# A change to a kernel

A Trainium2 kernel in raw Bass. Each change is traced through the code before it is run; then its result is given, and at the end why.

## The inputs

From the reference program:

~~~python
D_MODEL = 2048
BATCH = 1
SEQ = 1024
DEPTH = 1
DEC_BATCH = 1
DEC_SEQ = 64
PAST_LEN = 256
CHUNK = 64
E_POOL = 1024
N_POOL_GROUPS = 4
POOL_GROUP = E_POOL // N_POOL_GROUPS
POOL_WINDOWS = (2, 4, 8, 16)
POOL_BUF = max(POOL_WINDOWS) - 1
E_CONV = 1024
CONV_WIDTH = 3
CONV_BUF = CONV_WIDTH - 1
SPLIT_SIZES = (E_POOL, E_POOL, E_CONV, E_CONV, E_CONV, E_CONV, D_MODEL, D_MODEL)
IN_COLS = sum(SPLIT_SIZES)
SPLIT_IDX = tuple(int(i) for i in np.cumsum(SPLIT_SIZES)[:-1])
EPS = 1e-6
kernel_name = 'hybrid_pool_shortconv_gated_stream_step'
_drawn_inputs = setup_inputs
def setup_inputs(seed: int = 0) -> dict:
    key = jax.random.key(seed)
    ks = jax.random.split(key, 14)
    f32 = jnp.float32
    return {
        'x_prompt': jax.random.normal(ks[0], (BATCH, SEQ, D_MODEL), f32),
        'x_sample': jax.random.normal(ks[1], (DEC_BATCH, DEC_SEQ, D_MODEL), f32),
        'state_pool': jax.random.normal(ks[2], (DEPTH, DEC_BATCH, POOL_BUF, E_POOL), f32),
        'state_conv': jax.random.normal(ks[3], (DEPTH, DEC_BATCH, CONV_BUF, E_CONV), f32),
        'norm_g': 1.0 + 0.02 * jax.random.normal(ks[4], (DEPTH, D_MODEL), f32),
        'w_in': jax.random.normal(ks[5], (DEPTH, D_MODEL, IN_COLS), f32) * D_MODEL ** -0.5,
        'b_gate': 0.02 * jax.random.normal(ks[6], (DEPTH, 2 * D_MODEL), f32),
        'w_pool_mix': jax.random.normal(ks[7], (DEPTH, N_POOL_GROUPS, POOL_GROUP, POOL_GROUP), f32) * POOL_GROUP ** -0.5,
        'pool_scale': 1.0 + 0.02 * jax.random.normal(ks[8], (DEPTH, E_POOL), f32),
        'w_conv': jax.random.normal(ks[9], (DEPTH, CONV_WIDTH, E_CONV), f32) * CONV_WIDTH ** -0.5,
        'w_proj_pool': jax.random.normal(ks[10], (DEPTH, E_POOL, D_MODEL), f32) * E_POOL ** -0.5,
        'w_proj_conv': jax.random.normal(ks[11], (DEPTH, E_CONV, D_MODEL), f32) * E_CONV ** -0.5,
        'w_out': jax.random.normal(ks[12], (DEPTH, D_MODEL, D_MODEL), f32) * D_MODEL ** -0.5,
        'final_norm_g': 1.0 + 0.02 * jax.random.normal(ks[13], (D_MODEL,), f32),
    }
def setup_inputs(seed=0):
    import zlib
    import numpy as np
    out = dict(_drawn_inputs(seed))
    spreads = {}
    factors = {}
    for name, (base, spread) in spreads.items():
        noise = np.random.default_rng([zlib.crc32(name.encode()), seed]).standard_normal(out[name].shape)
        drawn = base * np.exp(spread * noise) if base else spread * noise
        out[name] = __import__('jax').numpy.asarray(drawn.astype(out[name].dtype))
    for name, factor in factors.items():
        out[name] = (out[name] * factor).astype(out[name].dtype)
    return out
~~~

## The kernel

This version passes the check below. Parts that the changes do not touch are left out, as marked.

~~~python
from contextlib import ExitStack
import concourse.bass as bass
from concourse import mybir
F32 = mybir.dt.float32
F32R = mybir.dt.float32r
ALU = mybir.AluOpType
ACT = mybir.ActivationFunctionType
P = 128
EPS = 1e-6
WINDOWS = (2, 4, 8, 16)
def bass_hybrid_stream_step(nc, x_prompt, x_sample, state_pool, state_conv, norm_g, w_in, b_gate,
                            w_pool_mix, pool_scale, w_conv, w_proj_pool, w_proj_conv, w_out,
                            final_norm_g, y_prompt, y_sample, new_pool_prompt, new_conv_prompt,
                            new_pool_sample, new_conv_sample):
    _, SEQ, D = x_prompt.shape
    DEC = x_sample.shape[1]
    E = w_proj_pool.shape[1]
    POOL_BUF = state_pool.shape[2]
    CONV_BUF = state_conv.shape[2]
    TAPS = w_conv.shape[1]
    GROUP = w_pool_mix.shape[2]
    HALO = POOL_BUF + CONV_BUF
    TOK = SEQ + DEC
    TH = TOK // 2
    HC = TH // 2
    A = 6 * P
    AH = A // 2
    B = TOK - A
    TT = -(-TOK // P)
    AT = A // P
    BT = -(-B // P)
    KD = D // P
    KE = E // P
    KQ = 4
    NG = E // GROUP
    R = 4
    assert KD == 4 * KQ and KE == 2 * KQ and NG == len(WINDOWS) and GROUP == 2 * P
    assert TH % 4 == 0 and TOK % P == DEC == BT * P - B
    NQ = 7
    TARGET = ((0, 0), (1, 1), (0, 1), (0, 1), (1, 1), (0, 0), (1, 0))
    XA, ZA, V, BG, CG, ZB, GA = (k * NG for k in range(7))
    GB = GA + 2 * NG
    ORDER, KIND = [], []
# ... lines 44 to 52 left out
    NOUT = D // (2 * P)
    H0, H1, YA, YB, M0, M1 = range(6)
    SIZES = (NIN, NIN, NOUT, NOUT, NOUT, NOUT)
    FIRST = [sum(SIZES[:ph]) for ph in range(7)]
    NP = FIRST[6]
    NS = NQ * NP
    CONV0 = 4 * NG
    GB0 = 8 * NG
    NB = D // P
    def phase(g):
        return max(ph for ph in range(6) if FIRST[ph] <= g)
    def is_partial(g):
        return phase(g) in (H1, M1)
# ... lines 66 to 76 left out
    def ring(g):
# ... lines 78 to 84 stand in the diff
    def is_kept(g):
        return g + 1 in (FIRST[H1], FIRST[M1])
    stored_after, n_stored = {}, [0, 0, 0]
    for g in range(FIRST[M1]):
        ph, j = phase(g), position(g)
# ... lines 90 to 94 left out
        stored_after[g] = n_stored[ring(g)]
    with ExitStack() as ctx:
        def sem(name):
            return ctx.enter_context(nc.semaphore(name))
        def tile(name, shape, dt=F32):
            return ctx.enter_context(nc.sbuf_tensor(name, [P, *shape], dt))
        OPS_B = NQ * KQ * 2 * TH * 4
        PB_B = 2 * TOK * 4
        XE_N = POOL_BUF + SEQ + POOL_BUF + DEC
        U_N = CONV_BUF + SEQ + CONV_BUF + DEC
        XE_B = -(-2 * XE_N * 4 // 32) * 32
        DS_B = 2 * 2 * HC * 4
        PB0 = OPS_B
        XE0 = PB0 + 3 * PB_B
        WS0 = XE0 + XE_B
        DS0 = WS0 + XE_B
# ... lines 111 to 115 left out
        def at(name, offset, shape, dt=F32):
            n = 4
            for k in shape:
                n *= k
            assert offset + n <= ARENA, name
            return nc.alloc_sbuf_tensor_at(name, [P, *shape], dt, offset=base + offset)
        ops = at("ops", 0, [NQ, KQ, 2, TH], F32R)
        ops_raw = [at(f"ops_raw{q}", q * KQ * 2 * TH * 4, [KQ, 2, TH]) for q in range(NQ)]
        pb = [at(f"pb{k}", PB0 + k * PB_B, [2, TOK]) for k in range(3)]
# ... lines 125 to 132 left out
        zb_sig = at("zb_sig", XE0, [2, TOK])
        cv = at("cv", WS0, [2, U_N - CONV_BUF])
# ... lines 135 to 144 stand in the diff
        vec_rows = at("vec_rows", TT * D * 4 + KE * TOK * 4 + D * 4, [P])
        state_rows = at("state_rows", TT * D * 4 + KE * TOK * 4 + D * 4 + P * 4, [E])
        h0raw = at("h0raw", PB0, [KE, TOK])
# ... lines 148 to 168 left out
        ident = tile("ident", [P])
        NVEC = 2 * KD + KE + TAPS * KE
        vec = tile("vec", [NVEC])
        state = tile("state", [KE, HALO])
# ... lines 173 to 181 left out
        part = nc.dram_tensor("part", (NIN, P, 2 * TOK), F32, kind="Internal").ap()
# ... lines 183 to 192 stand in the diff
        flat = [b[:, :, :].rearrange("p b n -> p (b n)") for b in ps]
# ... lines 194 to 211 left out
        def operand(ph):
            return (ops, ops_raw) if ph < M0 else (opm, opm_raw)
        V_B, V_S, V_W = 0, 2 * KD, 2 * KD + KE
# ... lines 215 to 221 left out
        def f32(a):
            return a.bitcast(F32)
        ident_made = sem("ident_made")
        const_set = sem("const_set")
        rows_landed = sem("rows_landed")
        setup_turned = sem("setup_turned")
        setup_copied = sem("setup_copied")
        g_landed = sem("g_landed")
        x_landed = [sem(f"x_landed{t}") for t in range(TT)]
# ... lines 231 to 233 left out
        x_scaled = sem("x_scaled")
        x_turned = sem("x_turned")
        h0_copied = sem("h0_copied")
        h1_copied = sem("h1_copied")
        h1_stored = sem("h1_stored")
        t_made = sem("t_made")
        raw_landed = [sem(f"raw_landed{k}") for k in range(3)]
        s_made = sem("s_made")
        w_hi = sem("w_hi")
        w_lo = sem("w_lo")
        product_done = sem("product_done")
        act_drained = sem("act_drained")
        dve_drained = sem("dve_drained")
        ops_hi = sem("ops_hi")
        ops_lo = sem("ops_lo")
        ops_landed = [sem(f"ops_landed{k}") for k in range(NQ)]
        tb_landed = sem("tb_landed")
        tb_made = sem("tb_made")
        tb_stored = sem("tb_stored")
        pb_landed = [sem(f"pb_landed{k}") for k in range(3)]
        pb_stored = [sem(f"pb_stored{k}") for k in range(3)]
# ... lines 255 to 266 left out
        ya_made = sem("ya_made")
# ... lines 268 to 274 left out
        yb_made = sem("yb_made")
# ... lines 276 to 279 left out
        merged = sem("merged")
# ... lines 281 to 305 left out
        def weights_of(g, h):
            ph, j = phase(g), position(g)
# ... lines 308 to 315 stand in the diff
            return raw_pair(2 * g + h)[:, :, c * P:(c + 1) * P]
# ... lines 317 to 332 left out
        def x_rows(t):
            return x_prompt[0, t * P:(t + 1) * P, :] if t < SEQ // P else x_sample[0]
        def y_rows(t):
            return y_prompt[0, t * P:(t + 1) * P, :] if t < SEQ // P else y_sample[0]
# ... lines 337 to 358 stand in the diff
            stored_before[g] = seen[ring(g)]
            seen[ring(g)] = stored_after[g]
# ... lines 361 to 365 left out
        def where(kind, i):
            return FIRST[H1] + [j for j in range(NIN) if KIND[j] == kind][i]
        def wait_product_drained(eng, s):
            if s in act_count:
                eng.wait_ge(act_drained, act_count[s])
            else:
                eng.wait_ge(dve_drained, dve_count[s])
        @block.sync
        def _(sp):
            def load_weights(m):
                if m >= 2 * NP + 2 * NB:
# ... lines 377 to 392 left out
            def load_partial(g):
# ... lines 394 to 410 left out
                else:
# ... lines 412 to 415 left out
                    own = FIRST[M0] + j - 1
                    sp.wait_ge(pb_stored[ring(own)], stored_after[own])
# ... lines 418 to 449 stand in the diff
                    sp.wait_ge(pb_stored[2], stored_before_gates)
# ... lines 451 to 472 left out
            def load_x_columns(j):
# ... lines 474 to 480 stand in the diff
                src = x_prompt[0, 0:A, j * 2 * P:(j + 1) * 2 * P].rearrange("(t p) c -> p t c", p=P)
                sp.dma_start(xcol[k][:, :, :], src).then_inc(xcol_landed[k], 16)
            def load_last_tokens(c):
                if c == 0:
                    for k in range(2):
                        sp.wait_ge(pb_stored[k], stored_before[FIRST[M0] + k])
# ... lines 487 to 493 stand in the diff
                sp.wait_ge(product_done, NS - NQ + 2)
                for t in range(BT):
                    sp.dma_start(res[0:rows(AT + t), t, :], x_rows(AT + t)).then_inc(res_landed, 16)
            def load_final(t):
                if t < 2:
                    for k in range(2):
                        sp.wait_ge(spilled[k], 16 * (NOUT // 2))
# ... lines 501 to 515 stand in the diff
            for s in range(NS):
                g, q = divmod(s, NQ)
# ... lines 518 to 526 left out
                if ph in (YA, YB) and q < 2:
                    load_gate((ph - YA) * NOUT + j, q)
                    if ph == YB:
# ... lines 530 to 541 stand in the diff
# ... lines 542 to 557 left out
        def _(pool):
# ... lines 559 to 571 left out
            for t in range(TT):
                r = rows(t)
                pool.wait_ge(var_made, t + 1)
                nc.gpsimd.tensor_tensor(rstd[0:r, t:t + 1], var[0:r, t:t + 1], power[0:r, t:t + 1], ALU.pow) \
                    .then_inc(rstd_made, 1)
# ... lines 577 to 588 stand in the diff
                        wait_product_drained(pool, NQ * g + q)
            def store_pair(g):
                ph, j, k = phase(g), position(g), ring(g)
                if is_kept(g):
                    return
                if ph == H0:
                    whole_pair(g)
                    pool.dma_start(part[j], out_tile(g)[:, :, :].rearrange("p c t -> p (c t)")).then_inc(pb_stored[k], 16)
                if ph == H1 and KIND[j] == "gate":
# ... lines 598 to 624 stand in the diff
                    pool.dma_start(part_m[j], out_tile(g)[:, :, :].rearrange("p c t -> p (c t)")) \
                        .then_inc(pb_stored[k], 16)
                if ph == M1:
                    pool.wait_ge(summed, 2 * j + 2)
                    pool.dma_start(spill[:, j * 2 * P:(j + 1) * 2 * P].rearrange("(t p) c -> p t c", p=P),
                                   xcol[j % 2][:, :, :]).then_inc(spilled[j % 2], 16)
            def store_states():
                pool.wait_ge(states_copied, 1)
                r = 0
                for dst in (new_pool_prompt, new_pool_sample, new_conv_prompt, new_conv_sample):
                    n = dst.shape[2]
                    pool.dma_start(dst[0, 0], so[r:r + n, :]).then_inc(states_stored, 16)
                    r += n
# ... lines 638 to 654 stand in the diff
# ... lines 655 to 663 left out
        def _(pe):
            def product(s):
# ... lines 666 to 669 left out
                if j == 0:
                    pe.wait_ge(ops_lo, NQ * ph + q + 1)
                if s == 0:
                    pe.wait_ge(h0_copied, TT)
                    pe.wait_ge(h1_copied, TT)
                elif q == 0 and g > 0:
                    wait_product_drained(pe, s - 2)
                elif q == 1 and g > 0:
                    wait_product_drained(pe, s - 2 if g == FIRST[M0] else s - 5)
# ... lines 679 to 693 left out
            def turn(t):
                r = rows(t)
# ... lines 696 to 702 stand in the diff
                    for k in range(KE):
                        mm = nc.tensor.transpose(flat[b][:, k * P:k * P + r],
                                                 xn[0:r, t, (a * KE + k) * P:(a * KE + k + 1) * P], ident[0:r, 0:r])
                    mm.then_inc(x_turned, 1)
# ... lines 707 to 733 left out
            def turn_last(cb):
# ... lines 735 to 738 left out
                for t in range(BT):
                    r = rows(AT + t)
                    mm = nc.tensor.transpose(flat[2 + cb % 2][0:r, t * P:(t + 1) * P],
# ... lines 742 to 754 stand in the diff
                ph, j = phase(g), g - FIRST[phase(g)]
                if ph == H1 and j < CONV0 and j % 4 == 3 and q >= 3:
# ... lines 757 to 785 left out
        def _(act):
# ... lines 787 to 797 left out
            def drain(s):
                g, q = divmod(s, NQ)
                if s not in act_count:
# ... lines 801 to 807 stand in the diff
                        act.wait_ge(ops_lo, NQ)
                act.wait_ge(product_done, s + 1)
                nc.scalar.copy(target(s), psum(s)).then_inc(act_drained, 1)
# ... lines 811 to 817 stand in the diff
                    act.wait_ge(h0_copied, TURNED_0)
# ... lines 819 to 832 left out
            def input_post(j, q):
# ... lines 834 to 845 left out
                if j < CONV0:
                    if r == 0 and q == 1:
# ... lines 848 to 854 stand in the diff
# ... lines 855 to 907 left out
            for t in range(0, TT, 2):
# ... lines 909 to 919 stand in the diff
                if t > 0:
                    act.wait_ge(row_squared, t)
# ... lines 922 to 933 stand in the diff
# ... lines 934 to 947 left out
                if ph == M1 and 2 <= j < 2 + KQ and q == 1:
                    c = j - 2
# ... lines 950 to 959 stand in the diff
                if kq == 0 and cb > 0:
# ... lines 961 to 980 left out
        def _(dve):
# ... lines 982 to 1032 left out
                    nc.vector.tensor_tensor(target(s), target(s), psum(s), ALU.add).then_inc(dve_drained, 1)
# ... lines 1034 to 1045 stand in the diff
            def first_operand_lo(o):
                dve.wait_ge(ops_hi, o + 1)
                if o in (1, 2):
# ... lines 1049 to 1073 stand in the diff
                c, k = divmod(k, i + 2)
                if c == 0 and k == 0:
                    dve.wait_ge(halo_set, 2 * i + 2)
# ... lines 1077 to 1082 stand in the diff
                src = xe[:, c, :] if k == 0 else ws[:, (k - 1) % 2, :]
                if k > 0:
                    dve.wait_ge(window_step, steps[0])
                if k <= i:
                    nc.vector.tensor_tensor(ws[:, k % 2, 2 * n - 1:XE_N], src[:, 2 * n - 1:XE_N],
                                            src[:, n - 1:XE_N - n], ALU.add).then_inc(window_step, 1)
                    steps[0] += 1
                else:
                    head = src[:, POOL_BUF:2 * POOL_BUF]
                    nc.vector.tensor_tensor(head, head, ratio[:, i, :], ALU.mult).then_inc(window_step, 1)
                    steps[0] += 1
                    dve.wait_ge(window_step, steps[0])
                    dve.wait_ge(pool_tails, 2 * i + 2)
                    own = xe[:, c, POOL_BUF:XE_N]
                    nc.vector.scalar_tensor_tensor(own, src[:, POOL_BUF:XE_N], 1.0 / w, own, ALU.mult, ALU.subtract) \
                        .then_inc(diff_made, 1)
# ... lines 1099 to 1144 left out
            def conv_out(i, c):
# ... lines 1146 to 1151 left out
                each.then_inc(yb_made, 1)
# ... lines 1153 to 1160 stand in the diff
                            .then_inc(mix_w_lo, 1)
# ... lines 1162 to 1212 left out
            def scale_last(cb):
# ... lines 1214 to 1218 left out
                g = fin_g[:, cols].rearrange("p (a n) -> p a n", a=1).broadcast_to([P, BT - 1, P])
# ... lines 1220 to 1229 stand in the diff
                src = flat[(2 * t + 1) % 4].rearrange("p (k n) -> p k n", n=P)[:, :, 0:r]
                nc.vector.tensor_copy(h1raw[:, :, t * P:t * P + r], src).then_inc(h1_copied, 1)
# ... lines 1232 to 1238 left out
            for t in range(TT):
                r = rows(t)
                if t + 1 < TT:
                    variance(t + 1)
# ... lines 1243 to 1258 stand in the diff
                g, q = divmod(s, NQ)
# ... lines 1260 to 1264 left out
                if g == 0 and q < 6:
                    first_operand_lo(q + 1)
                    if q in (0, 2):
# ... lines 1268 to 1275 stand in the diff
                    merge(g - 1, 1)
                if ph == M1 and j > 0 and q in (2, 3):
                    sum_columns(j - 1, q - 2)
                if ph == M1 and 2 <= j < 2 + KQ and q == 5:
                    c = j - 2
                    kts = slice(c * KQ, (c + 1) * KQ)
# ... lines 1282 to 1291 stand in the diff
                split_lo(n + R - 1)
# ... lines 1293 to 1340 left out
    depth, _, pool_buf, e_pool = inputs['state_pool'].shape
# ... lines 1342 to 1345 left out
    for i, shape in enumerate(outs):
# ... lines 1347 to 1350 left out
~~~

## The check

Each version is built for the chip and then run in the instruction-level simulator with its race detector on. The run must end, and the outputs must be finite and agree with the reference within bounds. A version can fail by a data race, a semaphore race, a deadlock, NaN or inf, wrong values, a read of memory that it has not written, or a refusal by the build. The simulator fills memory that was never written with NaN and refuses most reads of bytes that still belong to an earlier tile.

## Change 1, to the kernel above

~~~diff
--- before.py
+++ after.py
@@ -78,7 +78,7 @@
         ph = phase(g)
         if ph in (H0, H1):
             return (g - (ph == H1)) % 3
-        return (g - FIRST[ph] + (ph == M1)) % 2
+        return (g - FIRST[ph] + (ph in (YA, YB, M1))) % 2
     def position(g):
         ph = phase(g)
         return (g - FIRST[ph] + (ph in (H0, M0))) % SIZES[ph]
@@ -135,10 +135,11 @@
         gate = [at(f"gate{c}", PB0 + 2 * PB_B + c * TOK * 4, [TOK]) for c in range(2)]
         ma = [at(f"ma{c}", DS0 + c * TOK * 4, [TOK]) for c in range(2)]
         so = at("so", DS0, [E])
-        tb_in = {ph: at(f"tb_in{ph}", XE0 if ph < M1 else WS0, [4, TH if ph < M0 else AH])
-                 for ph in (H1, YA, YB, M0, M1)}
-        tb_out = {ph: at(f"tb_out{ph}", WS0 if ph < M1 else DS0, [4, TH if ph < M0 else AH])
-                  for ph in (H1, YA, YB, M0, M1)}
+        tb_in = at("tb_in", XE0, [4, TH])
+        ts = {ph: at(f"ts{ph}", WS0, [4, TH if ph < M0 else AH]) for ph in (H1, YA, YB, M0, M1)}
+        waiting = {ph: [at(f"waiting{ph}_{k}", place, [KQ, TH if ph < M0 else AH]) for k, place in enumerate(places)]
+                   for ph, places in ((H1, (XE0, WS0)), (YA, (XE0, WS0)), (YB, (XE0, WS0)), (M0, (XE0,)),
+                                      (M1, (WS0, DS0)))}
         xn = at("xn", 0, [TT, D])
         h1raw = at("h1raw", TT * D * 4, [KE, TOK])
         gbc = at("gbc", TT * D * 4 + KE * TOK * 4, [D])
@@ -183,10 +184,8 @@
         part_m = nc.dram_tensor("part_m", (NOUT, P, 2 * A), F32, kind="Internal").ap()
         gates = nc.dram_tensor("gates", (4 * NG, P, 2, TOK), F32, kind="Internal").ap()
         part_a = nc.dram_tensor("part_a", (NOUT, P, 2, TOK), F32, kind="Internal").ap()
-        rawq = {ph: nc.dram_tensor(f"rawq{ph}", (P, 4, KQ, TH if ph < M0 else AH), F32, kind="Internal").ap()
-                for ph in (H1, YA, YB, M0, M1)}
-        sumq = {ph: nc.dram_tensor(f"sumq{ph}", (P, 4, KQ, TH if ph < M0 else AH), F32, kind="Internal").ap()
-                for ph in (H1, YA, YB, M0, M1)}
+        opq = {ph: nc.dram_tensor(f"opq{ph}", (P, 8, KQ, TH if ph < M0 else AH), F32, kind="Internal").ap()
+               for ph in (H1, YA, YB, M0, M1)}
         raw_b = nc.dram_tensor("raw_b", (P, KD, B), F32, kind="Internal").ap()
         spill = nc.dram_tensor("spill", (A, D), F32, kind="Internal").ap()
         ps = [ctx.enter_context(nc.psum_tensor(f"ps{b}", [P, 2, 512], F32)) for b in range(4)]
@@ -308,8 +307,7 @@
             w, k0, c = {H0: lambda: (w_in, 0, ORDER[j]), H1: lambda: (w_in, E, ORDER[j]),
                         YA: lambda: (w_proj_pool, 0, j), YB: lambda: (w_proj_conv, 0, j),
                         M0: lambda: (w_out, 0, j), M1: lambda: (w_out, E, j)}[ph]()
-            rows = slice(k0 + h * KQ * P, k0 + (h + 1) * KQ * P)
-            return w[0, rows, c * 2 * P:(c + 1) * 2 * P].rearrange("(kt p) c -> p kt c", p=P)
+            return w[0, k0:k0 + E, c * 2 * P:(c + 1) * 2 * P].rearrange("(kt h p) c -> h p kt c", h=2, p=P)[h]
         def raw_pair(m):
             return raw[:, m % 3, :].rearrange("p (kt c) -> p kt c", c=2 * P)
         def raw_block(g, c, h):
@@ -337,22 +335,27 @@
         def rows(t):
             return P if t < SEQ // P else DEC
         block = ctx.enter_context(nc.Block())
-        BUILD = [(NQ * (FIRST[H0] + 4 + k) + 3, H1, k) for k in range(KQ)]
-        BUILD += [(NQ * (FIRST[H1] + GB0 + 1) + 2 + 5 * k, (YA, YB)[k // KQ], k % KQ) for k in range(2 * KQ)]
-        BUILD += [(NQ * (FIRST[YB] + 5) + 4 * k, M0, k) for k in range(KQ)]
-        BUILD += [(NQ * (FIRST[M0] + 2 + k) + 3, M1, k) for k in range(KQ)]
-        BUILD_AT = {s: e for e, (s, _, _) in enumerate(BUILD)}
-        BUILD_LOAD_AT = {max(s - 3, BUILD[e - 1][0] + 1 if e > 0 else 0): e for e, (s, _, _) in enumerate(BUILD)}
-        BUILT = {ph: sum(p <= ph for _, p, _ in BUILD) for ph in range(6)}
-        SOURCE = ((0, 0), (1, 0), (1, 1), (0, 3), (1, 2), (0, 2), (1, 3))
-        HI_LAG, LO_LAG = 4, 5
-        B11, B12 = h0raw[:, 0:KQ, 0:TH], h0raw[:, 0:KQ, TH:TOK]
-        B21, B22 = h0raw[:, KQ:KE, 0:TH], h0raw[:, KQ:KE, TH:TOK]
+        SUMS = [(NQ * (FIRST[H0] + 4 + k) + 3, H1, k) for k in range(KQ)]
+        SUMS += [(NQ * (FIRST[H1] + 4 * (k + 1)), YA, k) for k in range(KQ)]
+        SUMS += [(NQ * (FIRST[H1] + CONV0 + 4 * (k + 1)) + 4, YB, k) for k in range(KQ)]
+        SUMS += [(NQ * (FIRST[YB] + k + 1) + 1, (M0, M1)[k // KQ], k % KQ) for k in range(NOUT)]
+        SUMS_AT = {s: e for e, (s, _, _) in enumerate(SUMS)}
+        SUMMED = {ph: sum(p <= ph for _, p, _ in SUMS) for ph in range(6)}
+        SOURCE = (0, 4, 5, 3, 6, 2, 7)
+        def rounded_at(ph, o):
+            return NQ * (FIRST[ph] - 1) + o + (1 if o < len(waiting[ph]) else 4)
+        ROUNDED = {rounded_at(ph, o): (ph, o) for ph in range(H1, 6) for o in range(NQ)}
+        SPLIT = {rounded_at(ph, o) + 1: (ph, o) for ph in range(H1, 6) for o in range(NQ)}
+        h0_half = h0raw[:, :, :].rearrange("p (kt h) n -> p h kt n", h=2)
+        h1_half = h1raw[:, :, :].rearrange("p (kt h) n -> p h kt n", h=2)
+        B11, B12 = h0_half[:, 0, :, 0:TH], h0_half[:, 0, :, TH:TOK]
+        B21, B22 = h0_half[:, 1, :, 0:TH], h0_half[:, 1, :, TH:TOK]
         T1, T2, T3, T4 = ops_raw[1][:, :, 1, :], ops_raw[2][:, :, 1, :], B12, t4[:, :, :]
         FIRST_SUMS = ((T1, B12, B11), (T2, B22, T1), (T4, B21, T2), (T3, B22, B12))
         FIRST_SOURCE = (B11, T1, T2, B22, T3, B21, T4)
         MADE = {1: 1, 2: 2, 6: 3, 4: 4}
         TURNED_0 = -(-TH // P)
+        SETUP, SHARED = 4, 4
         stored_before = {}
         seen = [0, 0, 0]
         for g in range(FIRST[M1]):
@@ -418,32 +421,40 @@
                     sp.dma_start(pbm[ring(g)][:, :, :].rearrange("p c t -> p (c t)"), part_m[j]) \
                         .then_inc(pb_landed[ring(g)], 16)
             def load_operand(ph, o):
-                if o == 0:
-                    sp.wait_ge(tb_stored, 16 * BUILT[ph])
-                sp.wait_ge(product_done, NQ * (FIRST[ph] - 1) + o + 1)
-                kind, i = SOURCE[o]
-                sp.dma_start(operand(ph)[1][o][:, :, 1, :], (sumq if kind else rawq)[ph][:, i, :, :]) \
-                    .then_inc(ops_landed[o], 16)
-            def load_build(e):
-                _, ph, kt = BUILD[e]
+                if o < len(waiting[ph]):
+                    if o == 0:
+                        sp.wait_ge(tb_stored, 16 * SUMMED[ph])
+                    if ph == YA:
+                        for i in range(NG if o == 0 else 0):
+                            w = where("za", i)
+                            sp.wait_ge(pb_stored[ring(w)], stored_after[w])
+                        sp.wait_ge(yb_made, 2 * NG)
+                        sp.wait_ge(tb_stored, 16 * SUMMED[YB])
+                    if ph == YB:
+                        for i in range(NG if o == 0 else 0):
+                            w = where("zb", i)
+                            sp.wait_ge(pb_stored[ring(w)], stored_after[w])
+                        sp.wait_ge(ops_lo, NQ * YA + o + 1)
+                    if ph in (M0, M1):
+                        for i in range(KQ if o == 0 else 0):
+                            w = FIRST[YB] + (ph - M0) * KQ + i
+                            sp.wait_ge(pb_stored[ring(w)], stored_after[w])
+                        if ph == M0:
+                            sp.wait_ge(ops_lo, NQ * YB + 1)
+                        if o == 1:
+                            sp.wait_ge(merged, 2 * NOUT)
+                    dst = waiting[ph][o][:, :, :]
+                else:
+                    sp.wait_ge(product_done, NQ * (FIRST[ph] - 1) + o + 1)
+                    dst = operand(ph)[1][o][:, :, 1, :]
+                sp.dma_start(dst, opq[ph][:, SOURCE[o], :, :]).then_inc(ops_landed[o], 16)
+            def load_blocks(kt):
                 if kt == 0:
-                    if ph == H1:
-                        sp.wait_ge(h1_stored, 64)
-                        sp.wait_ge(ops_lo, NQ)
-                    for i in range(NG if ph in (YA, YB) else 0):
-                        w = where("za" if ph == YA else "zb", i)
-                        sp.wait_ge(pb_stored[ring(w)], stored_after[w])
-                    if ph == YA:
-                        sp.wait_ge(yb_made, 2 * NG)
-                    if ph in (M0, M1):
-                        for k in range(NOUT // 2):
-                            w = FIRST[YB] + (ph - M0) * NOUT // 2 + k
-                            sp.wait_ge(pb_stored[ring(w)], stored_after[w])
-                    if ph == M1:
-                        sp.wait_ge(tb_stored, 16 * BUILT[M0])
-                if e > 0:
-                    sp.wait_ge(tb_made, 4 * e)
-                sp.dma_start(tb_in[ph][:, :, :], rawq[ph][:, :, kt, :]).then_inc(tb_landed, 16)
+                    sp.wait_ge(h1_stored, 64)
+                    sp.wait_ge(ops_lo, NQ)
+                else:
+                    sp.wait_ge(tb_made, 4 * kt)
+                sp.dma_start(tb_in[:, :, :], opq[H1][:, 0:4, kt, :]).then_inc(tb_landed, 16)
             def load_gate(k, c):
                 i = 2 * k + c
                 if i < 2:
@@ -474,7 +485,7 @@
                 k = j % 2
                 if j < 2:
                     sp.wait_ge(gated, 4 * NOUT)
-                    sp.wait_ge(tb_stored, 16 * BUILT[M1])
+                    sp.wait_ge(ops_lo, NQ * M1 + 2)
                 else:
                     sp.wait_ge(spilled[k], 16 * (j // 2))
                     sp.wait_ge(squared, AT * (j - 1))
@@ -487,7 +498,7 @@
                 sp.dma_start(opb_raw[c][:, :, 1, :], raw_b[:, c * KQ:(c + 1) * KQ, :]) \
                     .then_inc(opb_landed[c], 16)
             def load_final_g():
-                sp.wait_ge(tb_made, 4 * BUILT[M1])
+                sp.wait_ge(ops_lo, NQ * M1 + 2)
                 sp.dma_start(fin_g[:, :], final_norm_g.rearrange("(a d) -> a d", a=1).broadcast_to([P, D])) \
                     .then_inc(fin_g_landed, 16)
             def load_last_rows():
@@ -501,15 +512,15 @@
                 else:
                     sp.wait_ge(fin_stored[t % 2], 16 * (t // 2))
                 sp.dma_start(fin[t % 2][:, :], spill[t * P:(t + 1) * P, :]).then_inc(fin_landed[t % 2], 16)
-            for r, src in ((V_B, b_gate[0].rearrange("(r c) -> r c", c=P)),
-                           (V_S, pool_scale[0].rearrange("(r c) -> r c", c=P)),
-                           (V_W, w_conv[0].rearrange("w (r c) -> (w r) c", c=P))):
-                sp.dma_start(vec_rows[r:r + src.shape[0], :], src).then_inc(rows_landed, 16)
-            sp.dma_start(state_rows[0:POOL_BUF, :], state_pool[0, 0]).then_inc(rows_landed, 16)
-            sp.dma_start(state_rows[POOL_BUF:HALO, :], state_conv[0, 0]).then_inc(rows_landed, 16)
-            for t in range(TT):
-                if t % 2 == 1:
-                    sp.dma_start(xn[0:rows(t), t, :], x_rows(t)).then_inc(x_landed[t], 16)
+            for t in range(1, TT, 2):
+                sp.dma_start(xn[0:rows(t), t, :], x_rows(t)).then_inc(x_landed[t], 16)
+                if t == 1:
+                    for r, src in ((V_B, b_gate[0].rearrange("(r c) -> r c", c=P)),
+                                   (V_S, pool_scale[0].rearrange("(r c) -> r c", c=P)),
+                                   (V_W, w_conv[0].rearrange("w (r c) -> (w r) c", c=P))):
+                        sp.dma_start(vec_rows[r:r + src.shape[0], :], src).then_inc(rows_landed, 16)
+                    sp.dma_start(state_rows[0:POOL_BUF, :], state_pool[0, 0]).then_inc(rows_landed, 16)
+                    sp.dma_start(state_rows[POOL_BUF:HALO, :], state_conv[0, 0]).then_inc(rows_landed, 16)
                 if t == 5:
                     for m in range(3):
                         load_weights(m)
@@ -530,12 +541,15 @@
                         load_first_branch(j, q)
                 if q == 4:
                     load_weights(2 * g + 4)
-                if ph < M1 and g + 1 == FIRST[ph + 1] and q > 0:
+                if ph < M1 and g + 2 == FIRST[ph + 1] and q == 5:
+                    for o in range(len(waiting[ph + 1])):
+                        load_operand(ph + 1, o)
+                if ph < M1 and g + 1 == FIRST[ph + 1] and q > len(waiting[ph + 1]):
                     load_operand(ph + 1, q - 1)
                 if H0 < ph and j == 0 and q == 0:
                     load_operand(ph, NQ - 1)
-                if s in BUILD_LOAD_AT:
-                    load_build(BUILD_LOAD_AT[s])
+                if ph == H0 and 4 <= g < 4 + KQ and q == 0:
+                    load_blocks(g - 4)
                 if ph == M1 and q == 2 and j < KQ:
                     load_last_tokens(j)
                 if ph == M1 and q == 2 and j == KQ:
@@ -577,12 +591,17 @@
             for i in (0, 2, 1, 3):
                 kq, th = divmod(i, 2)
                 pool.wait_ge(h1_copied, TT if th == 1 else TURNED_0)
-                pool.dma_start(rawq[H1][:, i, :, :], h1raw[:, kq * KQ:(kq + 1) * KQ, th * TH:(th + 1) * TH]) \
-                    .then_inc(h1_stored, 16)
-            def store_build(e):
-                _, ph, kt = BUILD[e]
+                pool.dma_start(opq[H1][:, i, :, :], h1_half[:, kq, :, th * TH:(th + 1) * TH]).then_inc(h1_stored, 16)
+            def store_sums(e):
+                _, ph, kt = SUMS[e]
                 pool.wait_ge(tb_made, 4 * e + 4)
-                pool.dma_start(sumq[ph][:, :, kt, :], tb_out[ph][:, :, :]).then_inc(tb_stored, 16)
+                pool.dma_start(opq[ph][:, 4:8, kt, :], ts[ph][:, :, :]).then_inc(tb_stored, 16)
+            def store_blocks(g, ph, kt):
+                n = TH if ph < M0 else AH
+                own = pb[ring(g)]
+                pool.dma_start(opq[ph][:, 0, kt, :], own[:, 0, 0:n]).then_inc(pb_stored[ring(g)], 16)
+                pool.dma_start(opq[ph][:, 2:4, kt, :], own[:, 1, 0:2 * n].rearrange("p (b n) -> p b n", n=n)) \
+                    .then_inc(pb_stored[ring(g)], 16)
             def whole_pair(g):
                 for q in range(NQ):
                     if q >= 3:
@@ -598,27 +617,20 @@
                     i = ORDER[j] - GA
                     pool.wait_ge(gate_made, 2 * [x for x in range(NIN) if KIND[x] == "gate"].index(j) + 2)
                     pool.dma_start(gates[i], pb[k][:, :, :]).then_inc(pb_stored[k], 16)
-                if ph == H1 and KIND[j] in ("za", "zb"):
-                    if KIND[j] == "za":
-                        i = ORDER[j] - ZA
-                        pool.wait_ge(ya_made, 4 * i + 4)
-                    else:
-                        i = ORDER[j] - ZB
-                        pool.wait_ge(yb_made, 2 * i + 2)
-                    kq, kt = divmod(2 * i, KQ)
-                    for th in range(2):
-                        pool.dma_start(rawq[YA if KIND[j] == "za" else YB][:, 2 * kq + th, kt:kt + 2, :],
-                                       pb[k][:, :, th * TH:(th + 1) * TH]).then_inc(pb_stored[k], 16)
+                if ph == H1 and KIND[j] == "za":
+                    i = ORDER[j] - ZA
+                    pool.wait_ge(ya_made, 4 * i + 4)
+                    store_blocks(g, YA, i)
+                if ph == H1 and KIND[j] == "zb":
+                    i = ORDER[j] - ZB
+                    pool.wait_ge(yb_made, 2 * i + 2)
+                    store_blocks(g, YB, i)
                 if ph == YA:
                     pool.wait_ge(gated, 2 * j + 2)
                     pool.dma_start(part_a[j], pb[k][:, :, :]).then_inc(pb_stored[k], 16)
                 if ph == YB:
                     pool.wait_ge(merged, 2 * j + 2)
-                    kh, kt = divmod(2 * j, KE)
-                    kq, kt = divmod(kt, KQ)
-                    for th in range(2):
-                        pool.dma_start(rawq[M0 + kh][:, 2 * kq + th, kt:kt + 2, :],
-                                       pb[k][:, :, th * AH:(th + 1) * AH]).then_inc(pb_stored[k], 16)
+                    store_blocks(g, (M0, M1)[j // KQ], j % KQ)
                     pool.dma_start(raw_b[:, 2 * j:2 * j + 2, :], pb[k][:, :, A:TOK]).then_inc(pb_stored[k], 16)
                 if ph == M0:
                     whole_pair(g)
@@ -638,17 +650,17 @@
             for s in range(NS):
                 g, q = divmod(s, NQ)
                 ph, j = phase(g), g - FIRST[phase(g)]
-                if q == 0:
-                    if ph == H1 and CONV0 < j <= GB0 and (j - CONV0) % 4 == 0:
-                        store_pair(g - 1)
-                    if g > 0 and not (phase(g - 1) == H1 and KIND[g - 1 - FIRST[H1]] in ("za", "zb")):
-                        store_pair(g - 1)
-                    if ph == H1 and j < CONV0 and j % 4 == 3:
+                if q == 0 and g > 0:
+                    if ph == H1 and 0 < j <= CONV0 and j % 4 == 0:
+                        store_pair(g - 2)
+                    if not (phase(g - 1) == H1 and KIND[g - 1 - FIRST[H1]] in ("za", "zb")):
                         store_pair(g - 1)
                     if ph == YA and j == 1:
                         store_states()
-                if s in BUILD_AT:
-                    store_build(BUILD_AT[s])
+                if q == 4 and ph == H1 and CONV0 < j <= GB0 and (j - CONV0) % 4 == 0:
+                    store_pair(g - 1)
+                if s - 2 in SUMS_AT:
+                    store_sums(SUMS_AT[s - 2])
             store_pair(NP - 1)
             pool.wait_ge(norm_step, 2)
             nc.gpsimd.tensor_tensor(rstd[:, 0:AT], var[:, 0:AT], power[:, 0:AT], ALU.pow).then_inc(norm_step, 1)
@@ -696,7 +708,7 @@
                 pe.wait_ge(x_scaled, t + 1)
                 for a in range(2):
                     b = (2 * t + a) % 4
-                    if t == 0:
+                    if t == SETUP:
                         pe.wait_ge(setup_copied, 2)
                     if t >= 2:
                         pe.wait_ge((h0_copied, h1_copied)[a], t - 1)
@@ -742,13 +754,16 @@
                                              ob[:, cb % 2, t * P:t * P + r], ident[:, :])
                 mm.then_inc(b_turned, 1)
             pe.wait_ge(ident_made, 2)
-            pe.wait_ge(rows_landed, 80)
-            nc.tensor.transpose(flat[0][:, 0:NVEC], vec_rows[0:NVEC, :], ident[0:NVEC, 0:NVEC]).then_inc(setup_turned, 1)
-            for k in range(KE):
-                mm = nc.tensor.transpose(flat[0][:, 512 + 32 * k:512 + 32 * k + HALO],
-                                         state_rows[0:HALO, k * P:(k + 1) * P], ident[0:HALO, 0:HALO])
-            mm.then_inc(setup_turned, 1)
             for t in range(TT):
+                if t == SETUP:
+                    pe.wait_ge(rows_landed, 80)
+                    pe.wait_ge(h0_copied, SETUP - 1)
+                    nc.tensor.transpose(flat[0][:, 0:NVEC], vec_rows[0:NVEC, :], ident[0:NVEC, 0:NVEC]) \
+                        .then_inc(setup_turned, 1)
+                    for k in range(KE):
+                        mm = nc.tensor.transpose(flat[0][:, 512 + 32 * k:512 + 32 * k + HALO],
+                                                 state_rows[0:HALO, k * P:(k + 1) * P], ident[0:HALO, 0:HALO])
+                    mm.then_inc(setup_turned, 1)
                 turn(t)
             for s in range(NS):
                 g, q = divmod(s, NQ)
@@ -801,7 +816,7 @@
                     return
                 if q == 0:
                     if g == FIRST[M0]:
-                        act.wait_ge(tb_made, 4 * BUILT[M0])
+                        act.wait_ge(ops_lo, NQ * M0 + 1)
                     elif stored_before[g] > 0:
                         act.wait_ge(pb_stored[ring(g)], stored_before[g])
                     if 0 < g < 3:
@@ -811,7 +826,9 @@
             def operand_hi(ph, o):
                 t, t_raw = operand(ph)
                 act.wait_ge(ops_landed[o], 16 * ph)
-                nc.scalar.copy(t[:, o, :, 0, :], t_raw[o][:, :, 1, :]).then_inc(ops_hi, 1)
+                act.wait_ge(product_done, NQ * (FIRST[ph] - 1) + o + 1)
+                src = waiting[ph][o][:, :, :] if o < len(waiting[ph]) else t_raw[o][:, :, 1, :]
+                nc.scalar.copy(t[:, o, :, 0, :], src).then_inc(ops_hi, 1)
             def first_operand_hi(o):
                 if o == 0:
                     act.wait_ge(x_turned, 2 * TURNED_0)
@@ -848,7 +865,7 @@
                         if i > 0:
                             act.wait_ge(ds_lo, 4 * i)
                         else:
-                            act.wait_ge(tb_made, 4 * BUILT[H1])
+                            act.wait_ge(ops_lo, NQ * H1 + 1)
                         nc.scalar.copy(xe[:, :, 0:POOL_BUF], zero[:, :, :]).then_inc(halo_set, 1)
                         nc.scalar.copy(xe[:, :, POOL_BUF + SEQ:2 * POOL_BUF + SEQ],
                                        state[:, 2 * i:2 * i + 2, 0:POOL_BUF]).then_inc(halo_set, 1)
@@ -909,11 +926,15 @@
                 act.dma_start(xn[0:rows(t), t, :], x_rows(t)).then_inc(x_landed[t], 16)
                 if t == 0:
                     act.dma_start(gbc[:, :], norm_g.broadcast_to([P, D])).then_inc(g_landed, 16)
-            def copy_first(t):
+            def copy_turned(t):
                 r = rows(t)
                 act.wait_ge(x_turned, 2 * t + 1)
                 src = flat[2 * t % 4].rearrange("p (k n) -> p k n", n=P)[:, :, 0:r]
                 nc.scalar.copy(h0raw[:, :, t * P:t * P + r], src).then_inc(h0_copied, 1)
+                if t >= SHARED:
+                    act.wait_ge(x_turned, 2 * t + 2)
+                    src = flat[(2 * t + 1) % 4].rearrange("p (k n) -> p k n", n=P)[:, :, 0:r]
+                    nc.scalar.copy(h1raw[:, :, t * P:t * P + r], src).then_inc(h1_copied, 1)
             for t in range(TT):
                 r = rows(t)
                 act.wait_ge(x_landed[t], 16)
@@ -922,12 +943,12 @@
                 nc.scalar.activation(junk[0:r, :], xn[0:r, t, :], ACT.Square, accum_out=ssq[0:r, t:t + 1]) \
                     .then_inc(row_squared, 1)
                 if t > 1:
-                    copy_first(t - 2)
-            copy_first(TT - 2)
+                    copy_turned(t - 2)
+            copy_turned(TT - 2)
             first_operand_hi(0)
             for n in range(R - 1):
                 split_hi(n)
-            copy_first(TT - 1)
+            copy_turned(TT - 1)
             for s in range(NS):
                 g, q = divmod(s, NQ)
                 ph, j = phase(g), g - FIRST[phase(g)]
@@ -950,10 +971,8 @@
                     act.wait_ge(opb_landed[c], 16)
                     nc.scalar.copy(opb[:, c * KQ:(c + 1) * KQ, 0, :], opb_raw[c][:, :, 1, :]) \
                         .then_inc(opb_hi, 1)
-                if ph < M1 and g + 1 == FIRST[ph + 1] and q >= HI_LAG:
-                    operand_hi(ph + 1, q - HI_LAG)
-                if H0 < ph and j == 0 and q < HI_LAG:
-                    operand_hi(ph, q + NQ - HI_LAG)
+                if s in ROUNDED:
+                    operand_hi(*ROUNDED[s])
             for n in range(NS, NW):
                 cb, kq = divmod(n - NS, 4)
                 split_hi(n + R - 1)
@@ -1034,12 +1053,13 @@
             def operand_lo(ph, o):
                 t, t_raw = operand(ph)
                 dve.wait_ge(ops_hi, NQ * ph + o + 1)
-                nc.vector.tensor_tensor(t[:, o, :, 1, :], t_raw[o][:, :, 1, :], f32(t[:, o, :, 0, :]), ALU.subtract) \
-                    .then_inc(ops_lo, 1)
+                src = waiting[ph][o][:, :, :] if o < len(waiting[ph]) else t_raw[o][:, :, 1, :]
+                nc.vector.tensor_tensor(t[:, o, :, 1, :], src, f32(t[:, o, :, 0, :]), ALU.subtract).then_inc(ops_lo, 1)
             def first_operand_sum(k):
                 dst, one, other = FIRST_SUMS[k]
                 if k == 0:
                     dve.wait_ge(h0_copied, TT)
+                    dve.wait_ge(x_turned, 2 * TT)
                 if k in (1, 2):
                     dve.wait_ge(t_made, k)
                 nc.vector.tensor_tensor(dst, one, other, ALU.subtract).then_inc(t_made, 1)
@@ -1049,25 +1069,37 @@
                     dve.wait_ge(t_made, o + 1)
                 nc.vector.tensor_tensor(ops[:, o, :, 1, :], FIRST_SOURCE[o], f32(ops[:, o, :, 0, :]), ALU.subtract) \
                     .then_inc(ops_lo, 1)
-            def build(e):
-                _, ph, _ = BUILD[e]
-                src, dst = tb_in[ph], tb_out[ph]
-                dve.wait_ge(tb_landed, 16 * e + 16)
-                if e > 0:
-                    dve.wait_ge(tb_stored, 16 * e)
-                else:
-                    dve.wait_ge(ops_lo, NQ)
-                if ph == M1:
-                    dve.wait_ge(merged, 2 * NOUT)
-                for k, (d, a, b) in enumerate(((dst[:, 0, :], src[:, 1, :], src[:, 0, :]),
-                                               (dst[:, 2, :], src[:, 3, :], src[:, 1, :]),
-                                               (dst[:, 1, :], src[:, 3, :], dst[:, 0, :]),
-                                               (dst[:, 3, :], src[:, 2, :], dst[:, 1, :]))):
+            def block_sums(e, steps):
+                _, ph, kt = SUMS[e]
+                n, dst = TH if ph < M0 else AH, ts[ph]
+                if ph == H1:
+                    src = [tb_in[:, i, :] for i in range(4)]
+                else:
+                    own = pb[ring(where("za" if ph == YA else "zb", kt) if ph < M0 else FIRST[YB] + (ph - M0) * KQ + kt)]
+                    src = [own[:, i // 2, i % 2 * n:(i % 2 + 1) * n] for i in range(4)]
+                if 0 in steps:
+                    if e > 0:
+                        dve.wait_ge(tb_stored, 16 * e)
+                    if ph == H1:
+                        dve.wait_ge(tb_landed, 16 * kt + 16)
+                    if ph == YA:
+                        dve.wait_ge(ya_made, 4 * kt + 4)
+                    if ph == YB:
+                        dve.wait_ge(yb_made, 2 * kt + 2)
+                    if ph in (M0, M1):
+                        dve.wait_ge(merged, 2 * ((ph - M0) * KQ + kt) + 2)
+                        dve.wait_ge(ops_lo, NQ * YB + 2)
+                for k, (d, one, other) in enumerate(((dst[:, 0, :], src[1], src[0]),
+                                                     (dst[:, 2, :], src[3], src[1]),
+                                                     (dst[:, 1, :], src[3], dst[:, 0, :]),
+                                                     (dst[:, 3, :], src[2], dst[:, 1, :]))):
+                    if k not in steps:
+                        continue
                     if k == 2:
                         dve.wait_ge(tb_made, 4 * e + 1)
                     if k == 3:
                         dve.wait_ge(tb_made, 4 * e + 3)
-                    nc.vector.tensor_tensor(d, a, b, ALU.subtract).then_inc(tb_made, 1)
+                    nc.vector.tensor_tensor(d, one, other, ALU.subtract).then_inc(tb_made, 1)
             steps = [0]
             def window(i, k):
                 w = WINDOWS[i]
@@ -1077,6 +1109,9 @@
                     dve.wait_ge(dve_drained, dve_count[NQ * (FIRST[H1] + 4 * i) + 6])
                     if i > 0:
                         dve.wait_ge(za_gated, 2 * i)
+                        dve.wait_ge(tb_stored, 16 * (SUMMED[H1] + i))
+                    else:
+                        dve.wait_ge(ops_lo, NQ * H1 + 2)
                 if c == 1 and k == 0:
                     dve.wait_ge(diff_made, 2 * i + 1)
                 n = 1 << k
@@ -1153,8 +1188,8 @@
             def input_post(j, q):
                 i, r = divmod(j, 4)
                 if j < CONV0:
-                    if r in (1, 2) and (r - 1) * NQ + q < 2 * (i + 2):
-                        window(i, (r - 1) * NQ + q)
+                    if r in (1, 2) and 0 <= (r - 1) * NQ + q - 2 < 2 * (i + 2):
+                        window(i, (r - 1) * NQ + q - 2)
                     if r == 2 and q == 1:
                         dve.wait_ge(mix_w_hi, i + 1)
                         nc.vector.tensor_tensor(mix_lo[:, :, :], mix_raw[:, :, :], f32(mix_hi[:, :, :]), ALU.subtract) \
@@ -1220,10 +1255,6 @@
                 nc.vector.tensor_tensor(own, own, g, ALU.mult).then_inc(b_scaled, 1)
                 own = res[0:DEC, BT - 1, cols]
                 nc.vector.tensor_tensor(own, own, fin_g[0:DEC, cols], ALU.mult).then_inc(b_scaled, 1)
-            dve.wait_ge(setup_turned, 2)
-            nc.vector.tensor_copy(vec[:, :], flat[0][:, 0:NVEC]).then_inc(setup_copied, 1)
-            nc.vector.tensor_copy(state[:, :, :], flat[0][:, 512:512 + 32 * KE].rearrange(
-                "p (j n) -> p j n", n=32)[:, :, 0:HALO]).then_inc(setup_copied, 1)
             def copy_second(t):
                 r = rows(t)
                 dve.wait_ge(x_turned, 2 * t + 2)
@@ -1243,16 +1274,19 @@
                 dve.wait_ge(rstd_made, t + 1)
                 nc.vector.scalar_tensor_tensor(xn[0:r, t, :], xn[0:r, t, :], rstd[0:r, t:t + 1], gbc[0:r, :],
                                                ALU.mult, ALU.mult).then_inc(x_scaled, 1)
-                if t > 1:
+                if 1 < t < SHARED + 2:
                     copy_second(t - 2)
-            copy_second(TT - 2)
+                if t == SETUP:
+                    dve.wait_ge(setup_turned, 2)
+                    nc.vector.tensor_copy(vec[:, :], flat[0][:, 0:NVEC]).then_inc(setup_copied, 1)
+                    nc.vector.tensor_copy(state[:, :, :], flat[0][:, 512:512 + 32 * KE].rearrange(
+                        "p (j n) -> p j n", n=32)[:, :, 0:HALO]).then_inc(setup_copied, 1)
             weight_sum(1)
             first_operand_lo(0)
             for n in range(R - 1):
                 split_lo(n)
                 if n + 2 < R:
                     weight_sum(n + 2)
-            copy_second(TT - 1)
             first_operand_sum(0)
             first_operand_sum(1)
             for s in range(NS):
@@ -1268,8 +1302,10 @@
                         first_operand_sum(q // 2 + 2)
                 if ph == H1:
                     input_post(j, q)
-                if s in BUILD_AT:
-                    build(BUILD_AT[s])
+                if s in SUMS_AT:
+                    block_sums(SUMS_AT[s], (0, 1))
+                if s - 1 in SUMS_AT:
+                    block_sums(SUMS_AT[s - 1], (2, 3))
                 if ph in (YA, YB) and q == 6:
                     merge(g, 0)
                 if q == 0 and g > 0 and phase(g - 1) in (YA, YB):
@@ -1282,10 +1318,8 @@
                     dve.wait_ge(opb_hi, c + 1)
                     nc.vector.tensor_tensor(opb[:, kts, 1, :], opb_raw[c][:, :, 1, :], f32(opb[:, kts, 0, :]),
                                             ALU.subtract).then_inc(opb_lo, 1)
-                if ph < M1 and g + 1 == FIRST[ph + 1] and q >= LO_LAG:
-                    operand_lo(ph + 1, q - LO_LAG)
-                if H0 < ph and j == 0 and q < LO_LAG:
-                    operand_lo(ph, q + NQ - LO_LAG)
+                if s in SPLIT:
+                    operand_lo(*SPLIT[s])
             drain(NS - 1)
             for n in range(NS, NW):
                 cb, kq = divmod(n - NS, 4)
~~~

### Trace

1. Hunks in order.
- `ring(g)`: YA and YB now shift parity by one, like M1.
- Arena: `tb_in`/`tb_out` per phase become one `tb_in` at XE0, `ts[ph]` at WS0, and `waiting[ph]` at XE0, WS0 or DS0.
- DRAM: `rawq` and `sumq` become `opq` with 8 blocks.
- `weights_of`: the halves of K interleave (`kt h p`).
- Tables: `BUILD` becomes `SUMS`, with `ROUNDED`, `SPLIT`, `h0_half`, `h1_half`, `SETUP`, `SHARED`.
- sync: `load_operand`, `load_blocks`, new gates on x columns and `fin_g`, setup loads after x tile 1.
- pool: `store_sums`, `store_blocks`, a moved store schedule.
- PE: setup transposes move to t == 4.
- Activation: `operand_hi` source, `copy_turned` also writes `h1raw`.
- Vector: `block_sums`, shifted `window`, moved setup copies.

2. Numbers. TOK = 1088, TH = 544, A = 768, AH = 384, B = 320, TT = 9, KD = 16, KE = 8, KQ = 4, NG = 4, NOUT = 8. SPLIT_SIZES give 12288 columns, or 48 pairs, but `w_in` columns past GB total 7*4+8+8 = 40 if GA spans 8 and GB 8, with XA..ZB taking 24. So NIN = 40. FIRST = 0, 40, 80, 88, 96, 104, NP = 112.

3. Ring parity. H1 uses (g-1)%3, YA (g-80+1)%2, YB (g-88+1)%2. With kept pair 79: H1 ring(79) = 78%3 = 0, and pair 80 (YA) is now ring 1. `position` for YA is g-80. In the kept case of M1, `g + 1 == FIRST[M1]`, g = 103 has M0 ring (103-96)%2 = 1, and M1 ring(104) = 1, position 0. M0 position is (g-96+1)%8, so g = 103 has position 0: the kept partial pairs with M1's first. For H1: g = 39 has ring 39%3 = 0 and g = 40 has ring 39%3 = 0. Consistent. YB's last, g = 95, has ring (7+1)%2 = 0; M0's first, g = 96, has ring 0 too, where before it was 1 then 0. Does anything break when 95 and 96 share ring 0? The drain of 96 waits on `act.wait_ge(ops_lo, NQ * M0 + 1)` in place of `tb_made`. That is NQ*4+1 = 29.

4. Does `ops_lo` ≥ 29 imply the stores of pair 95 on ring 0 are complete? `ops_lo` 29 is operand (M0, 0) split. It needs `ops_landed[0]`, whose load for (M0,0) in `load_operand` waits `tb_stored` ≥ 16*SUMMED[M0] and, for i in 0..3, the `pb_stored` of w = 88..91. SUMMED[M0] = 4+4+4+4 = 16. That covers pairs 88..91 only, not 95. The load occurs at `g + 2 == FIRST[ph + 1] and q == 5`, which is g = 94. So pair 95 has not even drained.

5. Question: what does the drain of 96 into pb[0] wait for, then? The Activation branch is `if g == FIRST[M0]: act.wait_ge(ops_lo, ...)`, `elif stored_before[g] > 0: act.wait_ge(pb_stored...)`. For g = 96 only the first branch runs. Previously `tb_made` ≥ 4*BUILT[M0] implied loads of 88..91 merely, and the ring of 96 was 0 against YB's last ring 1; ring 0's last was pair 94. The BUILD of M0 ran at NQ*(88+5)+4k, s = 651 to 663, before 94 finished, so that wait cannot have ordered pair 94's store against 96 either. So the purpose must be the tensor which pair 96 writes. `target(s)` is omitted; `pbm` is used in `load_partial` for M1 (`pbm[ring(g)]`), so M0 likely targets a `pbm` buffer of [2, A], whose place is in lines left out.

6. Where could `pbm` lie? A wait on `tb_made` of M0's builds guarded XE0/WS0 or h-space reads. `load_partial`'s left-out else branch waits `pb_stored[ring(own)]` with own = FIRST[M0]+j-1. The text `load_last_tokens(c)`: `for k in range(2): sp.wait_ge(pb_stored[k], stored_before[FIRST[M0] + k])` then writes `opb_raw`, which waits for YB's stores and so likely overlaps pb in part. `res` also lies in places left out. So `pb` after YB is reused in part for `opb`, and `pbm` may lie elsewhere. Its location is not printed. `store_pair(g)` in M0 stores `out_tile(g)`, again named apart from `pb[k]`. The 95/96 alias is then not shown, and the step is closed only so far: pbm's offset is left out.

7. `load_last_tokens` waits on `stored_before[96]` and `[97]`: for rings 0 and 1, all YB stores. The loop `seen[ring(g)] = stored_after[g]` follows the new ring, and rings 0, 1 both appear in YB. This closes irrespective of the swap.

8. `stored_after` and the number of stores. The `n_stored` increments are in lines 90 to 94, left out and unchanged by the diff. Old stores: za/zb pairs two DMAs (`for th in range(2)`), YB two plus `raw_b`, so three. New `store_blocks`: two DMAs, YB two plus `raw_b`. Counts agree, 32 and 48.

9. Which blocks does `store_blocks` write? `own[:, 0, 0:n]` to block 0, and `own[:, 1, 0:2n]` as blocks 2, 3. Block 1 (chunk 0, second half) is not stored. SOURCE = (0, 4, 5, 3, 6, 2, 7) never reads 1. Sums 4..7 come from `ts`. Old SOURCE: (0,0) raw0, (1,0) sum0, (1,1) sum1, raw3, sum2, raw2, sum3: now 0,4,5,3,6,2,7. Equal. For H1 all four raw blocks are stored, and `load_blocks` reads 0:4.

10. Interleaved K. A pair i holds chunks 2i, 2i+1; chunk 2i is row block 2i of E, i.e. kt = i, h = 0; blocks 0, 1 are h = 0 with th 0, 1, and 2, 3 are h = 1. The weights `(kt h p) c -> h p kt c` [h] take rows (2kt+h)*128+p. H0 uses `h0_half` "(kt h) n -> p h kt n" and H1 `h1_half[:, kq]`. M0 takes pairs 88..91 and M1 92..95, `(M0, M1)[j // KQ], j % KQ`. Consistent. `opb` and `raw_b`: `raw_b[:, 2j:2j+2]` remains in natural order, loaded `c*KQ:(c+1)*KQ` into opb. The tail product takes k tiles with weights by `split_*(n)`, n ≥ NS, through `load_weights(m)` with m ≥ 2*NP, in a left-out part. There `load_weights` for m >= 2*NP is separate from `weights_of` as far as the printed branch `if m >= 2 * NP + 2 * NB` shows; the `raw_block(g,c,h)` uses only phases. Tail columns seem to have own weights (`cb, kq = divmod(n - NS, 4)`), natural order in `w_out`; these lines are unchanged and left out.

11. Setup order. PE at t == 4: `h0_copied` ≥ 3 covers the read of flat[0] from t = 2 (2t%4 = 0), the latest user of flat[0]: t = 0, 2 use banks 0, 1; t = 1, 3 banks 2, 3. Turn 4 a = 0 uses b = 0 and waits `setup_copied` ≥ 2. Good. Vector at t == 4: `x_scaled` of 4 is incremented first, then copy_second(2), then waits `setup_turned` 2. PE needs `rows_landed` 80 and `h0_copied` 3 (tile 2, copied by Activation at t = 4, after its square of tile 4). That square waits `x_landed[4]`, and for t > 0 `row_squared`. `copy_turned(2)` needs x_turned 5, by PE turn(2). No cycle. Does Vector's `variance(5)` precede? It waits Activation's square of 5, which follows copy_turned(2) at t = 4 in order and then copy(3) after square 5. At t = 4 Vector's `variance(5)` needs square(5), which needs copy_turned(2), which needs turn(2), x_scaled 3 done. Good.

12. `vec_rows` 30 KiB-area overlap: the offset follows `gbc`, unchanged. sp loads at t == 1 precede the weights at t == 5. Good. PE turn for t ≥ 2: `pe.wait_ge((h0_copied, h1_copied)[a], t - 1)`. For h1: copies 0..3 by Vector, 4..8 by Activation. Can counts be met out of order? At t = 6, a = 1 waits h1_copied 5: copies 0..3 by Vector and 4 by Activation. Activation's copy 4 happens after x_turned 10, whose turn(4) waited `setup_copied` and, at t = 4 a = 1, h1_copied ≥ 3; turn(5) a = 1 waits 4, but copy 4 could come before copy 3?

13. Trace it: x_turned = 10 after turn(4). Copy 3 by Vector is done at t == 5 loop, `1 < t < 6`. Activation's copy_turned(4) is at t = 6 after square(6), needs x_turned 10. h1_copied could go 3 → 4 from Activation's copy 4 while Vector's copy 3 is pending. Then turn(5) a = 1 waits h1_copied ≥ 4 and writes bank (10+1)%4 = 3, last read by copy 3 (bank 7%4 = 3).

14. Is copy 3 ordered before copy 4 by another chain? Turn(5) needs x_scaled 6, by Vector at t = 5, issued before copy_second(3) in Vector order. Copy 3 is issued right after x_scaled 6 on Vector, waiting x_turned 8. Copy 4 needs x_turned 10, satisfied after turn(4), which needs `setup_copied` 2 (Vector t = 4) and h1_copied 3. Activation at t = 6: square(6) may be long done since it waits only x_landed[6] and `row_squared` 6. Activation at t = 6 then issues copy 4 of h0 and h1. Nothing there waits for h1_copied of tile 3.

15. So Vector at t = 5 does variance(6), waits rstd 6, the [128,2048] scale, then copy 3; meanwhile PE turn(4) finishes soon after `setup_copied`, and Activation copies tile 4. The wait `h1_copied` ≥ 4 of turn(5) a = 1 can be met by copies 0,1,2,4 as well as 0..3. Is turn(5)'s own x_scaled ≥ 6 a limit? It precedes copy 3 on Vector only. After x_scaled 6, PE runs 8 transposes of a = 0 and its h0 wait, then waits h1_copied ≥ 4, already true. It writes bank 3 while Vector's copy 3 of bank 3 may still run: nothing orders them. That is a wait met by different increments, from two engines unordered, on one semaphore, and behind it a conflict on PSUM bank pair 3.

16. On a likely schedule: Vector takes roughly 2 µs for the scale, PE's turn(4) less; Activation's square(6) waits for its x load. Either order leaves the increments of `h1_copied` by Vector (copy 3) and Activation (copy 4) mutually unordered around the wait for 4. Does turn(4)'s transposing imply copy 3? No: turn(4) a = 1 waits `h1_copied` ≥ 3 only. `x_turned` ≥ 10 does not either. `h1_copied` ≥ TT at s = 0 is fine.

17. Remaining places. `waiting[M1]` at DS0 and WS0 holds AH*4*4 = 6144 B each. `first_operand_sum(0)` waits x_turned 18. `load_operand(YB, 0)` waits `ops_lo` 15. `window` waits tb_stored SUMMED[H1]+i, in 16s units: `dve.wait_ge(tb_stored, 16 * (...))`. Sum for YA k = 3 at H1 j = 16, stored by pool s+2. `ops_lo, NQ * H1 + 2` at window(0): split at (H1,1) in s = 7*39+3, earlier than H1's windows. These order as needed.

18. Forecast. The pool, operand and layout changes hold in the printed lines, apart from left-out placements. `h1_copied` was incremented only by Vector, so its counts were ordered; it is now shared with Activation from tile 4 (`SHARED`), and PE's `pe.wait_ge((h0_copied, h1_copied)[a], t - 1)` at t = 5 can be met by copy 4 in place of copy 3. This is early in the run and exists on every schedule as an ambiguous wait. A semaphore race is forecast ahead of the PSUM race that it permits.

Verdict before the run: it fails with a semaphore race (chance of passing: 14 in 100).

### Result

The version failed with a semaphore race.

~~~text
SemaphoreRace: Activation (I-22190) increments semaphore 121:h1_copied from 4 to 5 and is not ordered after PE (I-1683)'s wait for it >= 4, which can be met by DVE (I-26032) (incremented it to 4) and also by this update: on hardware the wait may pass after either.
~~~

## Trying a fix

Steps 13 to 16 found this: PE's `h1_copied` wait for 4 (I-1683) can count Activation's increment, 4 to 5 here, instead of DVE's fourth (I-26032). Activation must count DVE's four copies before its first increment; waiting in `copy_turned` keeps the sharing intact.

~~~diff
--- before.py
+++ after.py
@@ -933,4 +933,5 @@
                 nc.scalar.copy(h0raw[:, :, t * P:t * P + r], src).then_inc(h0_copied, 1)
                 if t >= SHARED:
+                    act.wait_ge(h1_copied, SHARED)
                     act.wait_ge(x_turned, 2 * t + 2)
                     src = flat[(2 * t + 1) % 4].rearrange("p (k n) -> p k n", n=P)[:, :, 0:r]
~~~

Activation's increments now follow the four that PE's wait counts, so only Vector's copies can meet it. No cycle arises: Vector's copy 3 needs the square of tile 6, which Activation issues before copy 4. The remaining risk is a hidden second fault: `ts` and `cv` share WS0, and the printed lines show no wait on `tb_stored` before the convolution writes `cv`. That is likely to decide the run if left-out lines supply no order. Chance of passing: 62 in 100.

The patched version failed with a data race.

~~~text
RaceCondition: Single-core race (core 0)
WRITE(pb2_59) without proper synchronization with prior op READ(pb2_59) which is DVE instruction #723, but this WRITE is only synchronized with DVE instructions through #722. The current op is SDMA packets on HWDGE queue of SP (qSPDynamicHW) engines 0,1,2,3,4,5,6,7,8,9,10,11,12,13,14,15 (#117 on engine 0).
Prior Instruction I-27585 : DVE TensorTensor wait:S[ya_made]>=4 out=[dt.float32@ts2_77_set:[[2176, 128], [1, 544]]] in=[dt.float32@pb2_59_set+544:[[2176, 128], [1, 544]], dt.float32@pb2_59_set:[[2176, 128], [1, 544]]] op=AluOpType.subtract  update:S[tb_made]++1
[cut]
~~~

### A second try, on top of the first

The run shows no `h1_copied` race now; the fault it hid shows. The first step of YA's first `block_sums` (I-27585, DVE #723) reads `pb2`, and SP's DMA overwrites `pb2` ordered only through DVE #722; the message is cut. `store_pair` waits for `ya_made`, so `pb_stored` proves that the store read the pair, not that Vector did. Taking the sums from `pb` set this off. A store must follow all four steps. A wait in `store_blocks` supplies that for every later user of the ring, and applies to "zb" and YB too. The same slip is likely at WS0: `cv` overlaps `ts` still being stored, with no printed `tb_stored` wait. Vector therefore waits at each convolution group's second pair, before `cv` is likely written.

~~~diff
--- before.py
+++ after.py
@@ -598,4 +598,5 @@
                 pool.dma_start(opq[ph][:, 4:8, kt, :], ts[ph][:, :, :]).then_inc(tb_stored, 16)
             def store_blocks(g, ph, kt):
+                pool.wait_ge(tb_made, 4 * (SUMMED[ph] - KQ + kt + 1))
                 n = TH if ph < M0 else AH
                 own = pb[ring(g)]
@@ -1189,4 +1190,6 @@
             def input_post(j, q):
                 i, r = divmod(j, 4)
+                if CONV0 < j < GB0 and r == 1 and q == 0:
+                    dve.wait_ge(tb_stored, 16 * (SUMMED[H1] + i))
                 if j < CONV0:
                     if r in (1, 2) and 0 <= (r - 1) * NQ + q - 2 < 2 * (i + 2):
~~~

For YA's first sum the new count is 4 * (8 - 4 + 0 + 1) = 20, exactly the end of that sum, so `pb_stored` then covers Vector's reads. Each sum needs only sum stores that the pool issues earlier, so no printed cycle arises. At j = 17 the Vector wait asks for eight stored sums, which the pool has issued by pair 16. The risk is SP blocking longer in left-out `load_partial` lines, or another overlap of buffers hidden behind this race. Chance of passing: 62 in 100.

The patched version passed the check.

The pass confirms both count repairs together (not run on a chip). Stores now wait for the block sums and give up overlapping them. A wait on `tb_made` in `load_partial` instead was not run. The waits at "zb", YB and `cv` were not tested alone; the last guessed at left-out lines, as did the first try's forecast about `cv`, which the run did not bear out: no message names `cv`. "Each sum needs only sum stores" is false: sums also wait on `ya_made`, `yb_made`, `tb_landed`, or `merged` and `ops_lo`.

## Why change 1 failed

A count below the total, of equal increments from two unordered engines, does not say whose work is done. The check refuses an increment, equal to those counted, that the wait did not count when it is ordered neither after the wait nor after the increments that the wait counted. Before the change Vector alone incremented `h1_copied`.

The second rule: a buffer may be overwritten only after every reader, and one reader's semaphore speaks for another only if its increment is ordered after that other read. Before, sums read `tb_in`, so `pb_stored` sufficed.

On a chip (not run), turn(5), a = 1 could write `flat[3]` while Vector's copy of tile 3 reads it. The Trainium skill's PSUM page says a TensorE write overlapping a VectorE read in one bank and quadrant raises `PSUM_COLLISION` and mostly gives the reader wrong data.

The trace in hindsight. The forecast was right, and for the reported cause; steps 12 to 16 decided it. The trace missed the second fault: step 18 is false in saying that the pool changes hold in the printed lines. Step 9 checked which blocks are stored, not who else reads `pb`.

Step 2 is false in "12288 columns, or 48 pairs": 6*1024 + 2*2048 = 10240, 40 pairs. Its "7*4+8+8 = 40" is 44; 6*4+8+8 gives 40. Step 3 is false in "kept pair 79": `is_kept` holds for 39 and 103. Step 12's "30 KiB-area" has no support in the printed lines: `vec_rows` takes 512 bytes per partition, 114 KiB into the arena.

Steps 6 and 10 rested on left-out lines; where `pbm` lies stays open. The patched version lacks the PSUM race of steps 13 to 15, since turn(5) there needs all four Vector copies.

To carry over. When a change moves part of a semaphore's increments to a second engine, list for each intermediate wait which sets of increments reach its value, and check that every increment it does not count is ordered after the wait or after the increments that it counts. When it adds a reader to a buffer, check that whatever frees the buffer waits for that reader too.
